# A change to a kernel

A Trainium2 kernel in Tile. Each change is traced through the code before it is run; then its result is given, and at the end why.

## The inputs

From the reference program:

~~~python
D_MODEL = 1024
BATCH = 1
SEQ = 256
DEPTH = 2
MLA_HEADS = 4
MLA_NOPE = 128
MLA_ROPE = 64
MLA_V = 128
Q_LORA = 256
KV_LORA = 128
ROPE_THETA = 10000.0
MLA_WIDTH = MLA_HEADS * MLA_V
RWKV_WIDTH = D_MODEL - MLA_WIDTH
RWKV_HEAD = 64
RWKV_HEADS = RWKV_WIDTH // RWKV_HEAD
DECAY_LORA = 64
AAA_LORA = 64
MV_LORA = 32
GATE_LORA = 128
D_FF_DENSE = 2816
N_EXPERTS = 8
TOP_K = 2
D_FF_EXPERT = 3584
Q_BLOCK = 128
NORM_EPS = 1e-6
GN_EPS = 64e-5
L2_EPS = 1e-12
N_DENSE = (DEPTH + 1) // 2
N_MOE = DEPTH // 2
N_VRES = DEPTH - 1
MLA_COLS = Q_LORA + KV_LORA + MLA_ROPE
RWKV_COLS = 3 * RWKV_WIDTH + DECAY_LORA + AAA_LORA + GATE_LORA
kernel_name = 'hybrid_mla_rwkv7_moe_adaln'
~~~

The reference program's inputs, by name, type and shape:

~~~text
x: float32 [1, 256, 1024]
c: float32 [1, 1024]
positions: int32 [1, 256]
w_ada: float32 [2, 1024, 6144]
b_ada: float32 [2, 6144]
g_norm_mix: float32 [2, 1024]
g_norm_ffn: float32 [2, 1024]
w_in: float32 [2, 1024, 2240]
w_in_vres: float32 [1, 1024, 32]
g_q_norm: float32 [2, 256]
w_uq: float32 [2, 256, 768]
g_kv_norm: float32 [2, 128]
w_ukv: float32 [2, 128, 1024]
g_attn_out: float32 [2, 512]
mu_shift: float32 [2, 1792]
mu_shift_vres: float32 [1, 32]
w0: float32 [2, 512]
w2: float32 [2, 64, 512]
a0: float32 [2, 512]
a2: float32 [2, 64, 512]
g2: float32 [2, 128, 512]
v0: float32 [1, 512]
v2: float32 [1, 32, 512]
k_k: float32 [2, 512]
k_a: float32 [2, 512]
r_k: float32 [2, 8, 64]
ln_x_w: float32 [2, 512]
ln_x_b: float32 [2, 512]
w_out: float32 [2, 1024, 1024]
w_ffn_gate: float32 [1, 1024, 2816]
w_ffn_up: float32 [1, 1024, 2816]
w_ffn_down: float32 [1, 2816, 1024]
w_router: float32 [1, 1024, 8]
b_router: float32 [1, 8]
w_exp_gate: float32 [1, 8, 1024, 3584]
w_exp_up: float32 [1, 8, 1024, 3584]
w_exp_down: float32 [1, 8, 3584, 1024]
g_final: float32 [1024]
~~~

## The kernel

This version passes the check below. Parts that the changes do not touch are left out, as marked.

~~~python
from contextlib import ExitStack
import numpy as np
import concourse.bacc as bacc
import concourse.bass as bass
import concourse.tile as tile
from concourse import mybir
from concourse._compat import with_exitstack
from concourse.bass_utils import run_bass_kernel_spmd
F32 = mybir.dt.float32
F32R = mybir.dt.float32r
I32 = mybir.dt.int32
U8 = mybir.dt.uint8
AF = mybir.ActivationFunctionType
OP = mybir.AluOpType
AX = mybir.AxisListType
PSUM = bass.MemoryType.PSUM
NOSYNC = mybir.DependencyInfo(mybir.DependencyClass.NoSync, mybir.DependencyReason.DATA)
P = 128
D = 1024
KD = D // P
S = 256
NH, HD = 8, 64
MH, NOPE, ROPE = 4, 128, 64
QL, KVL = 256, 128
FF, FE, NE = 2816, 3584, 8
EPS, GN_EPS, L2_EPS = 1e-6, 64e-5, 1e-12
KDEC = float(np.exp(np.float64(-0.5)))
SCALE = float((NOPE + ROPE) ** -0.5)
ROWS = dict(gmix=(0, 8), gffn=(8, 8), gq=(16, 2), gkv=(18, 1), gout=(19, 4), mu=(23, 15), a0=(38, 4),
            v0=(42, 4), kk=(46, 4), ka=(50, 4), rk=(54, 4), lnw=(58, 4), lnb=(62, 4))
NROWS = 66
TUNE = [
# ... lines 33 to 37 left out
NHALF = 8
NF1 = 10
NRAW = 5
NRAWX = 6
NTOP = 3
NLOW = 1
NSG = 4
NWARM = (2, 0, 5)
LEVELS = [1, 2, 4, 8, 16]
def shape_constants():
# ... lines 48 to 69 left out
    f["invf"] = np.tile(inv.astype(np.float32), 4)[:, None]
# ... lines 71 to 89 left out
def tile_trunk(ctx: ExitStack, tc: tile.TileContext, a, out, fo, mo):
    nc = tc.nc
    sync = nc.sync
    cst = ctx.enter_context(tc.tile_pool(name="cst", bufs=1))
    tiny = ctx.enter_context(tc.tile_pool(name="tiny", bufs=6))
    rawp = ctx.enter_context(tc.tile_pool(name="raw", bufs=NRAW))
    psp = ctx.enter_context(tc.tile_pool(name="psum", bufs=7, space=PSUM))
    midctx = ctx.enter_context(ExitStack())
    mid = midctx.enter_context(tc.tile_pool(name="mid", bufs=1))
    def bank(name="ps", bufs=None, dt=F32):
        return psp.tile([P, 512], dt, name=name, tag="ps", bufs=bufs)
    crow = cst.tile([8, P], F32, name="crow")
    sync.dma_start(crow, a["c"].rearrange("b (k p) -> (b k) p", p=P))
    c0, call = fo["blk"][0], sum(n for _, n in fo.values())
    cf, cf2 = cst.tile([P, c0], F32, name="cf"), mid.tile([P, call - c0], F32, name="cf2")
    C = {k: cf[:, o:o + n] if o < c0 else cf2[:, o - c0:o - c0 + n] for k, (o, n) in fo.items()}
    sync.dma_start(cf[:, 0:P], a["cf"][:, 0:P])
    prow = [mid.tile([NROWS, P], F32, name=f"prow{l}") for l in range(2)]
    sync.dma_start(prow[0], a["par"][0])
    x = cst.tile([P, 2, D], F32, name="x")
    cm = mid.tile([P, sum(n for _, n in mo.values())], U8, name="cm")
    M = {k: cm[:, o:o + n] for k, (o, n) in mo.items()}
    ident, ones = C["ident"], C["ones"]
    posi = mid.tile([P, S], I32, name="posi")
    def late_loads():
        sync.dma_start(cf[:, P:], a["cf"][:, P:c0])
        sync.dma_start(cf2, a["cf"][:, c0:])
        sync.dma_start(posi, bass.AP(tensor=a["positions"].tensor, offset=a["positions"].offset, ap=[[0, P], [1, S]]))
    power = cst.tile([P, 1], F32, name="power")
    nc.vector.memset(power, -0.5)
    def rsqrt(v, shape, add=0.0, mul=1.0):
        w = v
        if add:
            w = tiny.tile(shape, F32, name="rw", tag=f"rw{shape[1]}")
            nc.vector.tensor_scalar(w, v, mul, add, op0=OP.mult, op1=OP.add)
        y = tiny.tile(shape, F32, name="ry", tag=f"ry{shape[1]}")
# ... lines 126 to 128 left out
        t = tiny.tile(shape, F32, name="rt", tag=f"rt{shape[1]}")
        nc.vector.tensor_scalar(y.bitcast(I32), w.bitcast(I32), -0.5, float(0x5F3759DF),
                                op0=OP.mult, op1=OP.add)
        for _ in range(3):
# ... lines 133 to 136 left out
    def raw_tile():
        return rawp.tile([P, 2048], F32, name="raw", tag="raw")
    def mm(ps, w, x, start, stop, left):
        nc.tensor.matmul(ps, w if left else x, x if left else w, start=start, stop=stop)
    def products(steps, left=False):
        for ps, wh, wl, xh, xl, first, last in steps:
            mm(ps, wh, xh, first, False, left)
            mm(ps, wh, xl, False, False, left)
        for ps, wh, wl, xh, xl, first, last in steps:
            mm(ps, wl, xh, False, last, left)
    def behind(op, first):
        if first is not None:
            tc.add_manual_dep(op.ins, first.ins.name, NOSYNC, reason="order")
    def split(hi, lo, src, first=(None, None), pool=False):
        if pool:
            return nc.scalar.copy(hi, src), nc.gpsimd.tensor_sub(lo, src, hi.bitcast(F32))
        c = nc.scalar.copy(hi, src)
        behind(c, first[0])
        v = nc.vector.tensor_sub(lo, src, hi.bitcast(F32))
        behind(v, first[1])
        return c, v
    par = []
    def columns(l):
        pt = bank("pt")
        nc.tensor.transpose(pt[:, :NROWS], prow[l], ident[:NROWS, :NROWS])
        pc = cst.tile([P, NROWS], F32, name=f"par{l}")
        nc.vector.tensor_copy(pc, pt[:, :NROWS])
        par.append({k: pc[:, o:o + n] for k, (o, n) in ROWS.items()})
        omu = cst.tile([P, 15], F32, name=f"omu{l}")
        nc.vector.tensor_scalar(omu, par[l]["mu"], -1.0, 1.0, op0=OP.mult, op1=OP.add)
        oka = cst.tile([P, 4], F32, name=f"oka{l}")
        nc.vector.tensor_scalar(oka, par[l]["ka"], -1.0, 1.0, op0=OP.mult, op1=OP.add)
        par[l]["omu"], par[l]["oka"] = omu, oka
    pt = bank("pt")
    nc.tensor.transpose(pt[:, :8], crow, ident[:8, :8])
    ccol = cst.tile([P, 8], F32, name="ccol")
    nc.scalar.activation(ccol, pt[:, :8], AF.Sigmoid)
    nc.vector.tensor_tensor(ccol, ccol, pt[:, :8], op=OP.mult)
    condr = mid.tile([P, 8, 32], F32, name="condr")
    nc.vector.tensor_copy(condr, ccol[:, :, None].to_broadcast([P, 8, 32]))
    modT = [cst.tile([P, 48], F32, name=f"modT{l}") for l in range(2)]
    rows = {}
    def ada_block(l, blk, on_pe=False, raw_tile=raw_tile, first=None):
        ba = a["b_ada"]
        bb = mid.tile([P, 512], F32, name="bb", tag="bb", bufs=1)
        nc.gpsimd.dma_start(bb, bass.AP(tensor=ba.tensor, offset=ba.offset + l * 6 * D + blk * 2048,
                                        ap=[[512, 4], [0, 32], [1, 512]]))
        ps = acc = None
        for k in range(KD):
            raw = raw_tile()
            sync.dma_start(raw, a["w_ada"][l, k * P:(k + 1) * P, blk * 2048:(blk + 1) * 2048])
            if on_pe:
                ps = ps or psp.tile([P, 512], F32, name="ada", tag="ada", bufs=1)
# ... lines 190 to 203 left out
        if not on_pe:
            ps = psp.tile([P, 512], F32, name="ada", tag="ada", bufs=1)
# ... lines 206 to 208 left out
        if (l, blk) == (1, 2):
            ms = cst.tile([P, 512], F32, name=f"ms1{blk}")
        else:
            ms = mid.tile([P, 512], F32, name="ms", tag="ms", bufs=2)
# ... lines 213 to 220 left out
    def spread_rows(l, c, dst, put=nc.scalar.copy):
        ms, g0 = rows[l, c // 2], 2 * (c % 2)
        for n, g in enumerate((g0, g0 + 1)):
            pg = bank("pg")
            nc.tensor.matmul(pg, ones[32 * g:32 * g + 1, :], ms[32 * g:32 * g + 1, :], start=True, stop=True,
                             tile_position=(32 * g, 0))
            put(dst[n], pg)
    def gate_rows(l, which, gt=None):
        if gt is None:
            both = raw_tile()
            gt = [both[:, n * 512:(n + 1) * 512] for n in range(2)]
        spread_rows(l, 5 if which else 2, gt)
        return gt
    def run(*threads):
        live = [[gen, weight, 0.0] for gen, weight in threads]
        while live:
            for t in list(live):
                t[2] += t[1]
                while t[2] >= 1:
                    t[2] -= 1
                    try:
                        next(t[0])
                    except StopIteration:
                        live.remove(t)
                        break
    cosT = mid.tile([P, S], F32, name="cosT")
    sinT = mid.tile([P, S], F32, name="sinT")
    def rotary_tables(pool, first):
        ang = pool.tile([P, S], F32, name="ang", tag="f1", bufs=NF1)
        behind(nc.vector.tensor_copy(ang, posi), first)
        nc.vector.tensor_scalar(ang, ang, C["invf"], None, op0=OP.mult)
        k = pool.tile([P, S], F32, name="kturn", tag="f1", bufs=NF1)
# ... lines 253 to 266 left out
    def norm_of(i, junk, first=None, act=None):
        ss = tiny.tile([P, 2], F32, name="ss")
        for n in range(2):
            squared[0] = nc.scalar.activation(junk(), x[:, i, n * 512:n * 512 + 512], AF.Square, accum_out=ss[:, n:n + 1])
            behind(squared[0], act)
        w = tiny.tile([P, 1], F32, name="w")
        behind(nc.vector.tensor_scalar(w, ss[:, 0:1], ss[:, 1:2], EPS * D, op0=OP.add, op1=OP.add), first)
        return rsqrt(w, [P, 1])
    squared = [None]
    def scales(res, junk, acc=None, gt=None, late=False, first=(None, None)):
# ... lines 277 to 288 left out
    def modulation(l, which):
        sh0, sc0 = (0, 8) if which == 0 else (24, 32)
        am = tiny.tile([P, 8], F32, name="am")
        nc.vector.scalar_tensor_tensor(am, modT[l][:, sc0:sc0 + 8], 1.0, par[l]["gffn" if which else "gmix"],
                                       op0=OP.add, op1=OP.mult)
        return am, modT[l][:, sh0:sh0 + 8]
    def normed(i, rs, dst):
        for n in range(2):
            cs = slice(n * 512, n * 512 + 512)
            nc.vector.tensor_scalar(dst[:, cs], x[:, i, cs], rs[i], float(np.sqrt(D)), op0=OP.mult, op1=OP.mult)
        return dst
    def affine(q, dst, src, mul, add):
        if q % 2:
            return nc.scalar.activation(dst, src, AF.Identity, scale=mul, bias=add)
        return nc.vector.tensor_scalar(dst, src, mul, add, op0=OP.mult, op1=OP.add)
# ... lines 304 to 321 left out
    vkeep = mid.tile([P, 4, S], F32, name="vkeep")
    mark = {}
    def mixer(l, side, branch=()):
        pr, tune = par[l], TUNE[l]
        mp = ctx2.enter_context(tc.tile_pool(name=f"mix{l}", bufs=1, reuse_waits="tile"))
        mq = ctx2.enter_context(tc.tile_pool(name=f"few{l}", bufs=1, side="right", reuse_waits="tile"))
        def slot(shape, name, dt=F32):
            return mp.tile(shape, dt, name=name, tag="slot", bufs=tune["nslot"])
        def half(shape, name):
            return mp.tile(shape, F32, name=name, tag="half", bufs=NHALF)
        def f1(name, dt=F32):
            return mq.tile([P, S], dt, name=name, tag="f1", bufs=NF1)
# ... lines 334 to 372 left out
        rs, _ = scales(lambda: mq.tile([P, 512], F32, name="res", tag="cq"), lambda: half([P, 512], "junk"), *branch)
# ... lines 374 to 383 left out
        def late(dst, src):
            op = q2.dma_start(dst, src)
            if l:
                behind(op, mark["pool"])
# ... lines 388 to 394 left out
        ZA = [slot([P, 4, 2, P], f"ZA{i}") for i in range(2)]
# ... lines 396 to 399 left out
        def need(*keys):
            while not all(k in have for k in keys):
                yield
        def shift(ps, dst, m, n=P):
            pm = mq.tile([P, S + 1], F32, name="pm", tag="pm", bufs=3)
            nc.gpsimd.memset(pm[:n, 0:1], 0.0)
            nc.scalar.activation(pm[:n, 1:S + 1], ps, AF.Copy, scale=pr["mu"][:n, m:m + 1])
            nc.vector.scalar_tensor_tensor(dst, ps, pr["omu"][:n, m:m + 1], pm[:n, 0:S], op0=OP.mult, op1=OP.add)
# ... lines 408 to 411 left out
        cq = mq.tile([P, 2, S], F32, name="cq", tag="cq")
# ... lines 413 to 424 left out
            def plain(t, m, key):
                for j in range(4):
                    shift(next(tiles), t[:, j, :], m + j)
                    yield
                have.add(key)
# ... lines 430 to 450 left out
        def prepare():
            yield from need("wa")
            tw = mq.tile([65, S], F32, name="tw")
# ... lines 454 to 480 left out
            s0 = mp.tile([P, 4], F32, name="s0")
# ... lines 482 to 501 left out
            nr = mp.tile([P, 2, NH], F32, name="nr")
# ... lines 503 to 520 left out
            ZR = [slot([P, 4, 2, P], f"ZR{i}") for i in range(2)]
# ... lines 522 to 580 left out
        def cols(t, b, odd):
            return t.rearrange("p h (n two b) -> p h n two b", two=2, b=b)[:, :, :, odd, :]
        def sums(ps, terms, first, last):
            for q, term in enumerate(terms):
                for h in range(NH):
                    lhs, rhs = term(h)
                    nc.tensor.matmul(ps[:, h, :], lhs, rhs, start=first and q == 0 and h == 0,
                                     stop=last and q == len(terms) - 1, skip_group_check=True)
        def heads_bank(name):
            return bank(name).rearrange("p (h n) -> p h n", h=NH)
        def recurrence(i):
# ... lines 592 to 594 left out
            LT = product(Bt, ZA, i, M["mstrict"], f"LT{i}", nr)
            yield
            blocks = [slice(o, o + 32) for o in range(0, P, 32)]
            def tiles32(terms):
                ps = bank()[:, :NH * 32].rearrange("p (h n) -> p h n", h=NH)
                for h in range(NH):
                    for o, lhs, rhs in terms(h):
                        nc.tensor.matmul(ps[o, h, :], lhs, rhs, start=True, stop=True)
                return ps
            def diagonal(name):
                return mq.tile([P, NH, 32], F32, name=name, tag=name, bufs=2)
            Y = slot([P, NH, P], f"Y{i}")
# ... lines 607 to 614 left out
            for b in LEVELS[1:]:
                ps = tiles32(lambda h: [(r, LT[r, h, r], Xd[r, h, :]) for r in blocks])
                W = diagonal("Wd")
# ... lines 618 to 632 left out
            W = diagonal("Wd")
# ... lines 634 to 640 left out
            X, W = half([P, NH, 64], "X"), half([P, NH, 64], "W")
# ... lines 642 to 665 left out
            RK = product(Kt, ZR, i, M["mincl"], "RK")
            RB = product(Bt, ZR, i, M["mincl"], "RB")
# ... lines 668 to 676 left out
            U = half([P, NH, HD], "U")
            nc.vector.tensor_tensor(U, ps, nr[:, :, None].to_broadcast([P, NH, HD]), op=OP.mult)
            if i == 0:
# ... lines 680 to 693 left out
                zv["S"] = mp.tile([P, 4, HD], F32, name="S0")
# ... lines 695 to 703 left out
            sm = tiny.tile([P, NH], F32, name="sm")
# ... lines 705 to 710 left out
            sv_ = tiny.tile([P, NH], F32, name="sv_")
# ... lines 712 to 723 left out
            h_, l_ = (mp.tile([P, 4, P], F32R, name=nm, tag="half", bufs=NHALF) for nm in ("zh", "zl"))
# ... lines 725 to 727 left out
        def spread(col):
            pb = bank("pb")[:, :S]
            for i in range(2):
                dg = mq.tile([P, P], F32, name="dg", tag="dg", bufs=2)
                nc.vector.tensor_scalar(dg, ident, col[:, i:i + 1], None, op0=OP.mult)
                nc.tensor.matmul(pb[:, i * P:(i + 1) * P], ones, dg, start=True, stop=True)
            return pb
        def attention():
# ... lines 736 to 754 left out
            qs = tiny.tile([P, 2], F32, name="qs")
# ... lines 756 to 759 left out
            def rotate(src):
                ps = bank()[:, :S]
                nc.tensor.matmul(ps, C["rot"], src, start=True, stop=True)
                t = f1("rt_")
                nc.vector.tensor_mul(t, sinT, ps)
                nc.gpsimd.tensor_mul(src, src, cosT)
                return t
# ... lines 767 to 793 left out
            def plain_parts(h):
                kno, qn = f1("kno"), f1("qn")
                ps = bank()[:, :S]
                nc.tensor.matmul(ps, ukv[0][:, h * P:(h + 1) * P], ckv, start=True, stop=True)
                nc.scalar.copy(kno, ps)
                ps = bank()[:, :S]
                for k in range(2):
                    nc.tensor.matmul(ps, uqn[k][:, h * P:(h + 1) * P], cq[:, k, :], start=k == 0, stop=k == 1)
                nc.scalar.copy(qn, ps)
                nope[h] = kno, qn
# ... lines 804 to 807 left out
            def scores(h):
                scs = []
                kno, qn = nope.pop(h)
                for i in range(2):
# ... lines 812 to 820 left out
                    mx = tiny.tile([P, 1], F32, name="mx")
                    nc.vector.tensor_reduce(mx, sc[:, :n], axis=AX.X, op=OP.max, negate=True)
                    sm_ = tiny.tile([P, 1], F32, name="sm_")
                    nc.scalar.activation(sc[:, :n], sc[:, :n], AF.Exp, bias=mx, accum_out=sm_)
                    ri = tiny.tile([P, 1], F32, name="ri")
# ... lines 826 to 829 left out
            def values(h):
# ... lines 831 to 836 left out
                PT = mq.tile([P, 3 * P], F32, name="PT", tag="PT", bufs=2)
# ... lines 838 to 845 left out
            def squares(h, sq):
                for i in range(2):
                    nc.tensor.matmul(sow[:, i, :], sq[:, i * P:(i + 1) * P], ones[:, 0:64], start=h == 0 and i == 0,
                                     stop=h == MH - 1, skip_group_check=True)
# ... lines 850 to 870 left out
        def rsqrt_rows(st):
            v = tiny.tile([P, 2, 2], F32, name="lat")
            nc.vector.tensor_scalar(v[:, 0, :], st[:, 0, :], 1.0 / QL, None, op0=OP.mult)
            nc.vector.tensor_scalar(v[:, 1, :], st[:, 1, :], 1.0 / KVL, None, op0=OP.mult)
            y = rsqrt(v.rearrange("p w i -> p (w i)"), [P, 4], EPS)
            return y.rearrange("p (w i) -> p w i", w=2)
        def wout(g, k):
            if k % 2 == 0:
                zv["wout"] = raw_tile().rearrange("p (k n) -> p k n", k=2)
                r0 = g * 512 + k * P
                sync.dma_start(zv["wout"], a["w_out"][l, r0:r0 + 2 * P, :].rearrange("(k p) n -> p k n", p=P))
            whi, wlo = slot([P, D], "wohi", F32R), slot([P, D], "wolo", F32R)
            split(whi, wlo, zv["wout"][:, k % 2, :], pool=(4 * g + k) in tune["wp"])
            return whi, wlo
# ... lines 885 to 919 left out
    def dense_ffn(l, side, mix):
        fd = ctx2.enter_context(tc.tile_pool(name="ffndown", bufs=1, reuse_waits="tile"))
        fp = ctx2.enter_context(tc.tile_pool(name="ffn", bufs=1, reuse_waits="tile"))
        fr = ctx2.enter_context(tc.tile_pool(name="ffnraw", bufs=1, reuse_waits="tile"))
        fq = ctx2.enter_context(tc.tile_pool(name="start", bufs=1, side="right", reuse_waits="tile"))
        def raw_of(pool, tag, n):
            return lambda: pool.tile([P, 2048], F32, name=tag, tag=tag, bufs=n)
        down_raw, side_raw = raw_of(fd, "rawd", 2), raw_of(fr, "raws", 3)
        def slot(shape, name, dt=F32):
            return fp.tile(shape, dt, name=name, tag="slot", bufs=12)
        nt, lag, ends = FF // P, 2, []
        hid, raws, gates = {}, {}, []
        def up_weights(t, first=(None, None)):
# ... lines 933 to 941 left out
            for nm in ("w_ffn_gate", "w_ffn_up"):
                whi, wlo = (slot([P, KD, P], n_, F32R) if t else fq.tile([P, KD, P], F32R, name=n_, tag=n_, bufs=2)
# ... lines 944 to 949 left out
        rs, _ = scales(lambda: fq.tile([P, 512], F32, name="res", tag="res", bufs=2),
                    lambda: fq.tile([P, 512], F32, name="junk", tag="junk"), *mix)
        hh, hl, after = norm_T(slot, modulation(l, 1), rs)
        acc = [[bank("acc") for _ in range(2)] for _ in range(2)]
        def up(t):
            ps = bank().rearrange("p (w n) -> p w n", w=2)
            for w, (whi, wlo) in enumerate(up_weights(t, after if t < 4 else (None, None)) if t else first):
                products([(ps[:, w, :], whi[:, k, :], wlo[:, k, :], hh[k], hl[k], k == 0, k == KD - 1)
                          for k in range(KD)], True)
            sg = fp.tile([P, S], F32, name="sg", tag="sg", bufs=2)
            nc.scalar.activation(sg, ps[:, 0, :], AF.Silu)
            nc.vector.tensor_mul(sg, sg, ps[:, 1, :])
            h_ = fp.tile([P, S], F32R, name="hidh", tag="hidh", bufs=4)
            l_ = fp.tile([P, S], F32R, name="hidl", tag="hidl", bufs=4)
            split(h_, l_, sg)
            hid[t] = h_, l_
        def down(t):
            c, j = divmod(t, 4)
            if t % 2 == 0:
                raws["down"] = down_raw().rearrange("p (k n) -> p k n", k=2)
                sync.dma_start(raws["down"], a["w_ffn_down"][0, t * P:(t + 2) * P, :].rearrange("(k p) n -> p k n", p=P))
            whi, wlo = slot([P, D], "dhi", F32R), slot([P, D], "dlo", F32R)
            split(whi, wlo, raws["down"][:, t % 2, :])
            h_, l_ = hid.pop(t)
            steps = []
            for i in range(2):
                for n in range(2):
                    cs, ts = slice(n * 512, n * 512 + 512), slice(i * P, i * P + P)
                    steps.append((acc[i][n], whi[:, cs], wlo[:, cs], h_[:, ts], l_[:, ts], t == 0, t == nt - 1))
            if t < nt - lag:
                products(steps)
                return
            ends.extend(steps)
            if t == nt - 1:
                for o in range(4):
                    products(ends[o::4])
        def steps():
            for t in range(nt + lag):
                if t < nt:
                    up(t)
                if t == nt:
                    gates.append(gate_rows(l, 1))
                if t >= lag:
                    down(t - lag)
                yield
        def others():
            for args in side:
                yield from ada_block(*args, raw_tile=side_raw, first=after[1])
        run((steps(), 1), (others(), 1))
        return acc, gates[0]
    def moe(l, mix):
        ep = ctx2.enter_context(tc.tile_pool(name="moe", bufs=1, reuse_waits="tile"))
        eq = ctx2.enter_context(tc.tile_pool(name="ahead", bufs=1, side="right", reuse_waits="tile"))
        PARTS = ((0, 512), (4 * 512, 384))
        TG, CAP = 3, 96
        def sources():
            def ups(e, s):
                c0, n = PARTS[s]
                for nm in ("w_exp_gate", "w_exp_up"):
                    for k in range(KD):
                        yield a[nm][0, e, k * P:(k + 1) * P, c0:c0 + 4 * n].rearrange("(k p) n -> p k n", p=P)
            def downs(e, s):
                c0, n = PARTS[s]
                for r0 in range(c0, c0 + 4 * n, 2 * P):
                    yield a["w_exp_down"][0, e, r0:r0 + 2 * P, :].rearrange("(k p) n -> p k n", p=P)
            work = [(e, s) for e in range(NE) for s in range(2)]
            yield from ups(*work[0])
            for prev, cur in zip(work, work[1:]):
# ... lines 1018 to 1020 left out
        def ring():
            top = lambda: eq.tile([P, 2048], F32, name="rawt", tag="rawt", bufs=NTOP)
            low = lambda: ep.tile([P, 2048], F32, name="rawy", tag="rawy", bufs=NLOW)
            more = lambda: ep.tile([P, 2048], F32, name="rawx", tag="rawx", bufs=NRAWX)
            every = [top] * NTOP + [low] * NLOW + [raw_tile] * NRAW + [more] * NRAWX
            while True:
                for t in every:
                    yield t()
        src, rings, ahead = sources(), ring(), []
        def issue():
            w, t = next(src), next(rings)
            m, n = w.shape[1:]
            t = t[:, :m * n].rearrange("p (k n) -> p k n", k=m)
            sync.dma_start(t, w)
            return t
        def load():
            return ahead.pop(0) if ahead else issue()
        ahead += [issue() for _ in range(NTOP + 1 + NLOW)]
        wr = ep.tile([P, KD, NE], F32, name="wr")
        nc.gpsimd.dma_start(wr, a["w_router"][0].rearrange("(k p) n -> p k n", p=P))
        br = ep.tile([P, NE], F32, name="br")
        bra = a["b_router"]
        nc.gpsimd.dma_start(br, bass.AP(tensor=bra.tensor, offset=bra.offset, ap=[[0, P], [1, NE]]))
        def res():
            return ep.tile([P, 512], F32, name="res", tag="sg", bufs=NSG)
        def junk():
            return ep.tile([P, 512], F32, name="junk", tag="gf", bufs=2)
        _, added = scales(res, junk, *mix, late=True)
        rs = [norm_of(0, junk, added)]
        square0 = squared[0]
        rs.append(norm_of(1, junk, added))
        am, sh = modulation(l, 1)
        wams = ep.tile([P, 2, P], F32, name="wams", tag="ohg", bufs=2)
        wam, wsh = (wams[:, i, :KD * NE].rearrange("p (k e) -> p k e", k=KD) for i in range(2))
        bc3 = lambda t: t[:, :, None].to_broadcast([P, KD, NE])
        behind(nc.vector.scalar_tensor_tensor(wam, wr, float(np.sqrt(D)), bc3(am), op0=OP.mult, op1=OP.mult), added)
        behind(nc.vector.tensor_tensor(wsh, wr, bc3(sh), op=OP.mult), added)
        xn = ep.tile([P, 2, D], F32, name="xn")
        xT = [ep.tile([P, KD, P], F32, name=f"xT{i}", tag="hid", bufs=2) for i in range(2)]
        lgT = ep.tile([64, P], F32, name="lgT", tag="gf", bufs=2)
        nc.gpsimd.memset(lgT, 0.0)
        early = [None, None]
        for i in range(2):
            for g in range(2):
                pt = bank("pt")
                for q in range(4):
                    k = 4 * g + q
                    nc.tensor.transpose(pt[:, q * P:(q + 1) * P], x[:, i, k * P:(k + 1) * P], ident)
                e = int(i == 1 and g == 0)
                op = (nc.vector.tensor_copy if e else nc.scalar.copy)(xT[i][:, 4 * g:4 * g + 4, :],
                                                                      pt.rearrange("p (k n) -> p k n", k=4))
                behind(op, added if e else square0)
                early[e] = op
        for i in range(2):
            pe = bank("pe")[:64, :P]
            for k in range(KD):
                routed = nc.tensor.matmul(pe[32 * i:32 * i + NE, :], wam[:, k, :], xT[i][:, k, :], start=k == 0, stop=k == KD - 1)
            op = (nc.vector.tensor_copy if i else nc.scalar.copy)(lgT[32 * i:32 * i + NE, :], pe[32 * i:32 * i + NE, :])
            if i == 0:
                early[0] = op
        ws = ep.tile([P, NE], F32, name="ws")
        behind(nc.vector.tensor_reduce(ws, wsh.rearrange("p k e -> p e k"), axis=AX.X, op=OP.add), early[1])
        pb = bank("pb")[:, :NE]
        nc.tensor.matmul(pb, ones, ws, start=True, stop=True)
        lb = ep.tile([P, NE], F32, name="lb")
        behind(nc.vector.tensor_add(lb, br, pb), early[1])
        for i in range(2):
            nm = tiny.tile([P, 1], F32, name="nm")
            nc.vector.tensor_scalar(nm, rs[i], float(np.sqrt(D)), None, op0=OP.mult)
            behind(nc.scalar.activation(xn[:, i, :], x[:, i, :], AF.Copy, scale=nm), early[0])
        pl = bank("pl")[:, :64]
        nc.tensor.transpose(pl, lgT, ident[:64, :64])
        for _ in range(NWARM[2]):
            nc.tensor.matmul(bank("warm"), xn[:, 0, :P], xn[:, 0, :512], start=True, stop=True)
        pl = pl.rearrange("p (i e) -> p i e", i=2)[:, :, :NE]
        def small(name, w=NE):
            return ep.tile([P, 2, w], F32, name=name)
        def bc(t):
            return t.to_broadcast([P, 2, NE])
        lg = small("lg")
        for i in range(2):
            nc.vector.scalar_tensor_tensor(lg[:, i, :], pl[:, i, :], rs[i], lb, op0=OP.mult, op1=OP.add)
        masks, tops = [], []
        cur = lg
        for r in range(2):
# ... lines 1106 to 1110 left out
            nc.vector.tensor_reduce(fi, pos, axis=AX.X, op=OP.min)
            nc.vector.tensor_tensor(mk, C["iota8"][:, None, :].to_broadcast([P, 2, NE]), bc(fi), op=OP.is_equal)
            masks.append(mk)
            tops.append(top)
            if r == 0:
                cur = small("lg2")
                nc.vector.scalar_tensor_tensor(cur, mk, -3.0e38, lg, op0=OP.mult, op1=OP.add)
        sel = small("sel")
        nc.vector.tensor_add(sel, masks[0], masks[1])
        pp = bank("pl")[:, :16].rearrange("p (i e) -> p i e", i=2)
        nc.tensor.matmul(pp[:, 0, :], C["before"], sel[:, 0, :], start=True, stop=True)
        nc.tensor.matmul(pp[:, 1, :], C["before"], sel[:, 1, :], start=True, stop=False)
        nc.tensor.matmul(pp[:, 1, :], ones, sel[:, 0, :], start=False, stop=True)
        slot_of = small("slot")
        nc.vector.scalar_tensor_tensor(slot_of, pp, 1.0, sel, op0=OP.add, op1=OP.mult)
        e2, w1, w2_ = small("e2", 1), small("w1", 1), small("w2", 1)
        nc.vector.tensor_sub(e2, tops[1], tops[0])
# ... lines 1128 to 1132 left out
        def gather(e):
            oh = ep.tile([P, 2, CAP], F32, name="oh", tag="oh", bufs=1)
            for i in range(2):
                sel_ = nc.vector.tensor_scalar(oh[:, i, :], C["iota"][:, :CAP], slot_of[:, i, e:e + 1], None, op0=OP.is_equal)
            g = gs[e] = ep.tile([P, KD, CAP], F32, name="g", tag="g", bufs=2)
            for k0 in range(0, KD, 4):
                ps = bank()[:, :4 * CAP].rearrange("p (k n) -> p k n", k=4)
                for k in range(4):
# ... lines 1141 to 1147 left out
        def way_back(e):
            ohT = st[e] = ep.tile([P, TG, S], F32, name="ohT", tag="ohT", bufs=2)
            pt = [bank("pt").rearrange("p (t n) -> p t n", t=2) for _ in range(2)]
            for i in range(2):
                oh = ep.tile([P, TG, 4, 32], F32, name="ohg", tag="ohg", bufs=2)
                nc.vector.tensor_scalar(oh, C["iota"][:, :CAP].rearrange("p (t n) -> p t n", t=TG)[:, :, None, :].to_broadcast([P, TG, 4, 32]),
                                        slot_of[:, i, e:e + 1], G[:, i, e:e + 1], op0=OP.is_equal, op1=OP.mult)
                for t in range(TG):
                    nc.tensor.transpose(pt[t // 2][:, t % 2, i * P:(i + 1) * P], oh[:, t].rearrange("p q n -> p (q n)"), ident)
            nc.scalar.copy(ohT[:, 0:2, :], pt[0])
            nc.vector.tensor_copy(ohT[:, 2, :], pt[1][:, 0, :])
        def up(e, s):
            n, g, pss = PARTS[s][1], gs[e], []
            for w in range(2):
                ps = [bank("up") for _ in range(TG)]
                for k in range(KD):
                    raw = load()[:, 0]
                    for t in range(TG):
                        for j in range(4):
                            nc.tensor.matmul(ps[t][32 * j:32 * j + 32, :n], g[:, k, 32 * t:32 * t + 32], raw[:, j * n:(j + 1) * n],
                                             start=k == 0, stop=k == KD - 1)
                pss.append(ps)
            return pss
        def product_of(s, pss):
            n, out = PARTS[s][1], []
            for t in range(TG):
                sg = ep.tile([P, 512], F32, name="sg", tag="sg", bufs=NSG)[:, :n]
                nc.scalar.activation(sg, pss[0][t][:, :n], AF.Silu)
                nc.vector.tensor_mul(sg, sg, pss[1][t][:, :n])
                out.append(sg)
            return out
        def hidden(s, sgs):
            nb = PARTS[s][1] // P
            hid = ep.tile([P, TG, 4, P], F32, name="hid", tag="hid", bufs=2)
            for t in range(TG):
                pt = bank("pt")
                for b in range(nb):
                    nc.tensor.transpose(pt[:, b * P:(b + 1) * P], sgs[t][:, b * P:(b + 1) * P], ident)
                (nc.vector.tensor_copy if t == 1 else nc.scalar.copy)(hid[:, t, :nb].rearrange("p b n -> p (b n)"), pt[:, :nb * P])
            return hid
        def down(s, hid, acc):
            nb = PARTS[s][1] // P
            for m in range(4 * nb):
                if m % 2 == 0:
                    raw = load()
                j, b = divmod(m, nb)
                for t in range(TG):
                    for q in range(4):
                        nc.tensor.matmul(acc[t][32 * q:32 * q + 32, :], hid[:, t, b, 32 * j:32 * j + 32], raw[:, m % 2, 256 * q:256 * q + 256],
                                         start=s == 0 and m == 0 and t != 1, stop=s == 1 and m == 4 * nb - 1, skip_group_check=True)
        def scatter(e, acc):
            ohT, end = st.pop(e), e == NE - 1
            y = ep.tile([P, TG, 256], F32, name="y", tag="y", bufs=1)
            if end:
                nc.vector.tensor_tensor(y[:, 0:2, :], acc[0], gq[0][:, None, :].to_broadcast([P, 2, 256]), op=OP.mult)
                nc.vector.tensor_tensor(y[:, 2, :], acc[1], gq[0], op=OP.mult)
            else:
                nc.scalar.copy(y[:, 0:2, :], acc[0])
                nc.vector.tensor_copy(y[:, 2, :], acc[1])
            if e == 0:
                fas.append(ep.tile([P, 2, D], F32, name="fa"))
            to = x if end else fas[0]
            for ts in ([0], [1]) if end else ([0, 1],):
                sc = [bank("sc")[:, :256 * len(ts)].rearrange("p (i n) -> p i n", i=len(ts)) for _ in range(4)]
                for i in ts:
                    for t in range(TG):
                        for q in range(4):
                            r = slice(32 * q, 32 * q + 32)
                            nc.tensor.matmul(sc[q][:, i - ts[0], :], ohT[r, t, i * P:(i + 1) * P], y[r, t, :],
                                             start=t == 0 and i == ts[0], stop=t == TG - 1, skip_group_check=True)
                for q in range(4):
                    dst = to[:, ts[0]:ts[-1] + 1, 256 * q:256 * q + 256]
                    if e == 0:
                        nc.vector.tensor_copy(dst, sc[q])
                    else:
                        nc.vector.tensor_add(dst, dst, sc[q])
                if end:
                    finish(ts[0])
        def prepare_end():
            gates.extend(gate_rows(l, 1, [ep.tile([P, 512], F32, name="gate", tag="gf", bufs=2) for _ in range(2)]))
            fa = fas[0]
            for i in range(2):
                for n in range(2):
                    cs = slice(n * 512, n * 512 + 512)
                    nc.gpsimd.tensor_mul(fa[:, i, cs], fa[:, i, cs], gates[n])
                    nc.gpsimd.tensor_add(x[:, i, cs], x[:, i, cs], fa[:, i, cs])
            pg, ms, g0 = bank("pg")[:, :256], rows[l, 2], 2
            for q in range(4):
                r, o = 32 * (g0 + q // 2), 256 * (q % 2)
                nc.tensor.matmul(pg[32 * q:32 * q + 32, :], ones[r:r + 1, 0:32], ms[r:r + 1, o:o + 256], start=True, stop=True,
                                 tile_position=(r, 32 * q))
            gq.append(ep.tile([P, 256], F32, name="gq"))
            nc.scalar.copy(gq[0], pg)
            gf.append(ep.tile([P, D], F32, name="gfin"))
            g = a["g_final"]
            nc.gpsimd.dma_start(gf[0], bass.AP(tensor=g.tensor, offset=g.offset, ap=[[0, P], [1, D]]))
            nc.gpsimd.tensor_scalar(gf[0], gf[0], float(np.sqrt(D)), None, op0=OP.mult)
        def finish(i):
            if not y:
                y.append(raw_tile().rearrange("p (i n) -> p i n", i=2))
            r = norm_of(i, res)
            for n in range(2):
                cs = slice(n * 512, n * 512 + 512)
                if n:
                    nc.scalar.activation(y[0][:, i, cs], x[:, i, cs], AF.Copy, scale=r)
                    nc.gpsimd.tensor_mul(y[0][:, i, cs], y[0][:, i, cs], gf[0][:, cs])
                else:
                    nc.vector.scalar_tensor_tensor(y[0][:, i, cs], x[:, i, cs], r, gf[0][:, cs], op0=OP.mult, op1=OP.mult)
            sync.dma_start(out[0, i * P:(i + 1) * P, :], y[0][:, i, :])
        gates, gf, gq, y = [], [], [], []
        after = gather(0)
# ... lines 1259 to 1264 left out
        no = ep.tile([P, 1], F32, name="no")
        nc.vector.tensor_reduce(no, Go.rearrange("p i e -> p (i e)"), axis=AX.X, op=OP.add)
        nc.vector.tensor_mul(Go, Go, G)
        pn = bank("pl")[:, :1]
        nc.tensor.matmul(pn, ones, no, start=True, stop=True)
        noi = ep.tile([P, 1], I32, name="noi")
        nc.vector.tensor_copy(noi, pn)
        def accumulators():
            both, one = bank("acc").rearrange("p (t n) -> p t n", t=2), psp.tile([P, 256], F32, name="acc2", tag="ada", bufs=1)
            return (both, one), [both[:, 0, :], both[:, 1, :], one]
        accs, prev = None, None
        for e, s in [(e, s) for e in range(NE) for s in range(2)] + [(None, None)]:
            if e is not None:
                sgs = product_of(s, up(e, s))
            if (e, s) == (0, 0):
                way_back(0)
            if prev:
                pe, ps_, hid = prev
                if ps_ == 0:
                    accs = accumulators()
                down(ps_, hid, accs[1])
            if e is not None:
                nxt = (e, s, hidden(s, sgs))
                if s == 0 and e + 1 < NE:
                    gather(e + 1)
                    way_back(e + 1)
            if prev and ps_ == 1:
                scatter(pe, accs[0])
            if (e, s) == (NE - 1, 0):
                prepare_end()
            prev = nxt
        over = nc.values_load(noi[0:1, 0:1], min_val=0, max_val=2 * S)
        with tc.If(over > 0):
            hTs = [ep.tile([P, 4, S], F32, name="hT", tag="hid", bufs=2) for _ in range(2)]
            hT = [hTs[k // 4][:, k % 4, :] for k in range(KD)]
            for k in range(KD):
                pt = bank("pt")[:, :S]
                for i in range(2):
                    nc.tensor.transpose(pt[:, i * P:(i + 1) * P], xn[:, i, k * P:(k + 1) * P], ident)
                nc.vector.tensor_scalar(hT[k], pt, am[:, k:k + 1], sh[:, k:k + 1], op0=OP.mult, op1=OP.add)
            with tc.For_i(0, NE, 1) as e:
                gc = ep.tile([P, 2], F32, name="gc")
                nc.vector.tensor_copy(gc, Go[:, :, bass.ds(e, 1)].rearrange("p i o -> p (i o)"))
                acc = [[bank("acc") for _ in range(2)] for _ in range(2)]
                for c in range(FE // 512):
                    raws = []
                    for nm in ("w_exp_gate", "w_exp_up"):
                        for g in range(2):
                            raw = next(rings).rearrange("p (k n) -> p k n", k=4)
                            sync.dma_start(raw, a[nm][0, bass.ds(e, 1), g * 512:(g + 1) * 512, c * 512:(c + 1) * 512]
                                           .rearrange("o (k p) n -> p (o k) n", p=P))
                            raws.append(raw)
                    rawd = []
                    for g in range(2):
                        raw = next(rings).rearrange("p (k n) -> p k n", k=2)
                        sync.dma_start(raw, a["w_exp_down"][0, bass.ds(e, 1), c * 512 + g * 256:c * 512 + (g + 1) * 256, :]
                                       .rearrange("o (k p) n -> p (o k) n", p=P))
                        rawd.append(raw)
                    for j in range(4):
                        ps = bank().rearrange("p (w n) -> p w n", w=2)
                        for w in range(2):
                            for k in range(KD):
                                nc.tensor.matmul(ps[:, w, :], raws[2 * w + k // 4][:, k % 4, j * P:(j + 1) * P], hT[k],
                                                 start=k == 0, stop=k == KD - 1)
                        sg = ep.tile([P, S], F32, name="sgo", tag="sg", bufs=NSG)
                        nc.scalar.activation(sg, ps[:, 0, :], AF.Silu)
                        nc.vector.tensor_mul(sg, sg, ps[:, 1, :])
                        for i in range(2):
                            for n in range(2):
                                nc.tensor.matmul(acc[i][n], sg[:, i * P:(i + 1) * P], rawd[j // 2][:, j % 2, n * 512:(n + 1) * 512],
                                                 start=c == 0 and j == 0, stop=c == FE // 512 - 1 and j == 3)
                for i in range(2):
                    for n in range(2):
# ... lines 1338 to 1344 left out
    for _ in range(4):
# ... lines 1346 to 1349 left out
    acc = None
    for l in range(2):
        with ExitStack() as ctx2:
            def side(need):
                yield from need(TUNE[l]["side"])
                for blk in (1, 2):
                    yield from ada_block(l, blk, first=mark.get("level4"))
                if l == 0:
                    columns(1)
# ... lines 1359 to 1365 left out
def layout(inputs):
# ... lines 1367 to 1369 left out
    for l in range(2):
        rows = {"gmix": n["g_norm_mix"][l], "gffn": n["g_norm_ffn"][l], "gq": n["g_q_norm"][l],
# ... lines 1372 to 1374 left out
                "rk": n["r_k"][l], "lnw": n["ln_x_w"][l], "lnb": n["ln_x_b"][l]}
        par.append(np.concatenate([np.reshape(rows[k], (-1, P)) for k in ROWS]))
    arrays = {k: n[k] for k in ("x", "c", "positions", "w_ada", "b_ada", "w_in", "w_in_vres", "w_uq", "w_ukv", "w0", "w2",
                                "a2", "g2", "v2", "w_out", "w_ffn_gate", "w_ffn_up", "w_ffn_down", "w_router", "b_router",
# ... lines 1379 to 1383 left out
def kernel(**inputs):
    arrays, fo, mo = layout(inputs)
    nc = bacc.Bacc("TRN2", target_bir_lowering=False, num_devices=1)
    aps = {k: nc.dram_tensor(f"in_{k}_dram", v.shape, mybir.dt.from_np(v.dtype), kind="ExternalInput").ap()
           for k, v in arrays.items()}
    out = nc.dram_tensor("out_0_dram", (1, S, D), F32, kind="ExternalOutput").ap()
    with tile.TileContext(nc) as tc:
        tile_trunk(tc, aps, out, fo, mo)
    r = run_bass_kernel_spmd(nc, [{f"in_{k}_dram": v for k, v in arrays.items()}], core_ids=[0])
    return r.results[0]["out_0_dram"]
~~~

## The check

Each version is built for the chip and then run in the instruction-level simulator with its race detector on. The run must end, and the outputs must be finite and agree with the reference within bounds. A version can fail by a data race, a semaphore race, a deadlock, NaN or inf, wrong values, a read of memory that it has not written, or a refusal by the build. The simulator fills memory that was never written with NaN and refuses most reads of bytes that still belong to an earlier tile. Tile gives a tile its slot at its first write; tiles of one tag take their slots in the order in which the code first writes them, while other ready work may be reordered; a deadlock over slots is found when the kernel is built. The race detector takes semaphore waits and drains, with what follows from them, as order. Queue order serves between TensorE's matmuls and transposes, except in the row-tile case below; on another engine it does not order a compute instruction's write after an earlier compute instruction's read, whatever the distance. It also counts as data races, when nothing orders them, two engines on one PSUM bank and 32-partition quadrant, reads included; two matmuls from different row tiles of one tiling mode into one bank and quadrant; and two Pool instructions in which different Q7 cores both read or both write the same 16 partitions, the cores being counted from each operand's start partition. A wait on an engine's compute instruction covers its earlier compute instructions. Most reads of SBUF or PSUM bytes last written under another tensor's name are refused, padding included.

## Change 1, to the kernel above

~~~diff
--- before.py
+++ after.py
@@ -1156,16 +1156,30 @@
                     nc.tensor.transpose(pt[t // 2][:, t % 2, i * P:(i + 1) * P], oh[:, t].rearrange("p q n -> p (q n)"), ident)
             nc.scalar.copy(ohT[:, 0:2, :], pt[0])
             nc.vector.tensor_copy(ohT[:, 2, :], pt[1][:, 0, :])
+        none = ep.tile([P, 512], F32R, name="none")
+        nc.gpsimd.memset(none.bitcast(F32), 0.0)
+        def third(e, out):
+            for arm in tc.Switch({mybir.EngineType.PE: fews[e]}, 2):
+                if arm == 0:
+                    yield 2
+                elif out is not None:
+                    nc.tensor.matmul(out, none[:, :P], none[:, :out.shape[-1]], start=True, stop=True, skip_group_check=True)
         def up(e, s):
             n, g, pss = PARTS[s][1], gs[e], []
             for w in range(2):
                 ps = [bank("up") for _ in range(TG)]
+                raws = []
+                def products(t, k):
+                    for j in range(4):
+                        nc.tensor.matmul(ps[t][32 * j:32 * j + 32, :n], g[:, k, 32 * t:32 * t + 32], raws[k][:, j * n:(j + 1) * n],
+                                         start=k == 0, stop=k == KD - 1)
                 for k in range(KD):
-                    raw = load()[:, 0]
-                    for t in range(TG):
-                        for j in range(4):
-                            nc.tensor.matmul(ps[t][32 * j:32 * j + 32, :n], g[:, k, 32 * t:32 * t + 32], raw[:, j * n:(j + 1) * n],
-                                             start=k == 0, stop=k == KD - 1)
+                    raws.append(load()[:, 0])
+                    for t in range(2):
+                        products(t, k)
+                for t in third(e, ps[2][:, :n]):
+                    for k in range(KD):
+                        products(t, k)
                 pss.append(ps)
             return pss
         def product_of(s, pss):
@@ -1185,16 +1199,21 @@
                     nc.tensor.transpose(pt[:, b * P:(b + 1) * P], sgs[t][:, b * P:(b + 1) * P], ident)
                 (nc.vector.tensor_copy if t == 1 else nc.scalar.copy)(hid[:, t, :nb].rearrange("p b n -> p (b n)"), pt[:, :nb * P])
             return hid
-        def down(s, hid, acc):
-            nb = PARTS[s][1] // P
+        def down(e, s, hid, acc):
+            nb, raws = PARTS[s][1] // P, []
+            def products(t, m):
+                j, b = divmod(m, nb)
+                for q in range(4):
+                    nc.tensor.matmul(acc[t][32 * q:32 * q + 32, :], hid[:, t, b, 32 * j:32 * j + 32], raws[m // 2][:, m % 2, 256 * q:256 * q + 256],
+                                     start=s == 0 and m == 0 and t != 1, stop=s == 1 and m == 4 * nb - 1, skip_group_check=True)
             for m in range(4 * nb):
                 if m % 2 == 0:
-                    raw = load()
-                j, b = divmod(m, nb)
-                for t in range(TG):
-                    for q in range(4):
-                        nc.tensor.matmul(acc[t][32 * q:32 * q + 32, :], hid[:, t, b, 32 * j:32 * j + 32], raw[:, m % 2, 256 * q:256 * q + 256],
-                                         start=s == 0 and m == 0 and t != 1, stop=s == 1 and m == 4 * nb - 1, skip_group_check=True)
+                    raws.append(load())
+                for t in range(2):
+                    products(t, m)
+            for t in third(e, acc[2] if s == 0 else None):
+                for m in range(4 * nb):
+                    products(t, m)
         def scatter(e, acc):
             ohT, end = st.pop(e), e == NE - 1
             y = ep.tile([P, TG, 256], F32, name="y", tag="y", bufs=1)
@@ -1265,10 +1284,15 @@
         no = ep.tile([P, 1], F32, name="no")
         nc.vector.tensor_reduce(no, Go.rearrange("p i e -> p (i e)"), axis=AX.X, op=OP.add)
         nc.vector.tensor_mul(Go, Go, G)
-        pn = bank("pl")[:, :1]
-        nc.tensor.matmul(pn, ones, no, start=True, stop=True)
+        pn = bank("pl")[:, :1 + NE]
+        nc.tensor.matmul(pn[:, :1], ones, no, start=True, stop=True)
+        for i in range(2):
+            nc.tensor.matmul(pn[:, 1:], ones, sel[:, i, :], start=i == 0, stop=i == 1)
         noi = ep.tile([P, 1], I32, name="noi")
-        nc.vector.tensor_copy(noi, pn)
+        nc.vector.tensor_copy(noi, pn[:, :1])
+        few = ep.tile([P, NE], I32, name="few")
+        nc.vector.tensor_scalar(few, pn[:, 1:], 64.5, None, op0=OP.is_le)
+        _, fews = nc.values_load_multi_w_load_instructions(few[0:1, :], [mybir.EngineType.PE], min_val=0, max_val=1)
         def accumulators():
             both, one = bank("acc").rearrange("p (t n) -> p t n", t=2), psp.tile([P, 256], F32, name="acc2", tag="ada", bufs=1)
             return (both, one), [both[:, 0, :], both[:, 1, :], one]
@@ -1282,7 +1306,7 @@
                 pe, ps_, hid = prev
                 if ps_ == 0:
                     accs = accumulators()
-                down(ps_, hid, accs[1])
+                down(pe, ps_, hid, accs[1])
             if e is not None:
                 nxt = (e, s, hidden(s, sgs))
                 if s == 0 and e + 1 < NE:
~~~

### Trace

1. The hunks, in order.
- Hunk 1: a new SBUF tile `none` [128, 512] F32R in `ep`, zeroed by a GpSimd memset through an F32 view. New generator `third` with a PE-only `tc.Switch` on `fews[e]`. `up` keeps all 8 `raws` and moves t = 2 into the switch. It touches "ps" banks named `up` and the tags rawt, rawy, raw, rawx.
- Hunk 2: `down` takes `e`, keeps its `raws`, and moves t = 2 (`acc2`, tag "ada") into the switch.
- Hunk 3: `pn` grows to 9 columns, two count matmuls are added, plus `few` (I32) and a PE register load of 8 values.
- Hunk 4: the call passes `pe`.

2. The counts. `pn[:, :1]` is written with start=True, then `pn[:, 1:]` with `start=i == 0`. Does the second start harm column 0? The Trainium skill, PSUM — Partial Sum Buffer, states that a first matmul clears the written-bits of the bank and leaves the data. Column 0's group is already complete, so its value stays. Trip i = 0 overwrites columns 1 to 8 and trip i = 1 adds, which gives tokens per expert. Both readers of `pn` run on VectorE. `few` is 1 where the count is at most 64.5, and an I32 output into SBUF is a legal conversion of 0.0 or 1.0.

3. Arm meaning. Index 0 (count above 64) yields t = 2 and runs the products. Index 1 runs the zero matmul. `slot_of` is (earlier tokens + 1) × sel, so slots reach the count if `C["iota"]` starts at 1. Group t = 2 covers columns 64 to 95 of `oh`, that is slots 65 to 96, and those are empty when the count is at most 64. If iota started at 0, slot 64 would fall in group 2 and a count of exactly 64 would be lost. The table is built in lines left out of shape_constants. The printed `+1.0` with `* sel` makes 0 mean "not chosen", which fits a table from 1.

4. Generator and loop. `yield 2` sits inside the arm 0 iteration, so the caller's products are traced while arm 0 is open. Resuming the generator then traces arm 1 and ends the switch. The mean count is 512/8 = 64, so both arms are likely to run across the experts. `fews` is assigned before the main loop, and so before the first `up`.

5. Values in arm 1. In `up`, `none[:, :P]` and `none[:, :n]` give zeros to `ps[2][:, :n]` on all 128 partitions, with n = 512 or 384, which fits one bank. Silu(0) × 0 = 0, so `hid[:, 2]` is zero and written in the `nb` blocks that `down` may read. In `down` with s = 0, `acc[2]` [128, 256] gets zeros with start=True. With s = 1, `out` is None, the arm is empty, and `acc2` keeps its zeros for `scatter`. `both` still gets start only at t = 0, m = 0 on each quadrant, and t = 1 overwrites on cleared bits, in the same order as before. `acc2` is a separate bank, so its later start clears nothing of `both`. The values close.

6. Raw slots. The ring order is 3 top, 1 low, 5 raw, 6 more, 15 in all, and each tag has as many bufs as places. Tile n therefore needs tile n−15 released. `ahead` creates tiles 0 to 4. For e = 0: w = 0 uses tiles 0 to 7, released at its switch. w = 1 uses 8 to 15, and tile 15 needs tile 0, released at the earlier switch. The (0, 1) ups use 16 to 31. `down` for s = 0 takes 16/2 = 8 tiles and for s = 1 takes 6. At most 8 tiles are held per switch, and tile n−15 always lies before the current group's first tile, since a group spans 7 positions. The "raw" tag is also used by `finish`, after the last group. The loads do not wait on a later switch, so no cycle forms here.

7. PSUM slots. "ps" has 7 bufs. `up` holds 6 banks until `product_of`. From (0, 1) onward `both` stays live from the s = 0 `down` to `scatter`. Trip (1, 0): `both` is live, plus 6 `up` banks, making 7, before and after the change. The third bank of each w is now first written inside the switch. For w = 1 it is the seventh slot, which needs the earlier `pt` and `sc` banks released. Their readers are VectorE and ScalarE instructions fed by matmuls traced earlier, none behind the switch. `pn` is freed once `few` is written, which precedes every switch. The count fits with no spare slot.

8. First write in two arms. `ps[2]` and `acc2` are first written in arm 0 or in arm 1, and their readers on ScalarE and VectorE are outside a switch dispatched on PE alone. The arms hold 32 matmuls against 1 in `up`, and 64 or 48 against 1 or 0 in `down`. The waits of the SP loads on released raws, and of the readers on PE, must be met on either path. The semaphore counts are generated by the builder and cannot be traced from printed lines. The Trainium skill does not say how such a switch is balanced. In arm 1 the raws' last readers are the t = 0, 1 products, which precede the switch on PE.

9. The operand `none`. Its only writer is `nc.gpsimd.memset(none.bitcast(F32), 0.0)`, under the same tensor name, covering all 512 columns, so no unwritten byte is read. GpSimd on SBUF is legal. The matmul reads it as F32R. Elsewhere F32R tiles are written through their F32R view: `nc.scalar.copy(hi, src)`, `tensor_sub(lo, ...)`. Here the producer writes plain F32. The Trainium skill, DMA: Bandwidth & Descriptors, treats a float32r destination as a cast, so the format counts as distinct from F32. Whether the builder refuses an F32R matmul operand whose producer wrote F32 is not stated. Zero has the same bits in either format, so values are safe. Both operands share the dtype, K = 128, M = 128, N ≤ 512.

10. Tiling mode. The zero matmul uses the full array, while its neighbours use column tiles with K = 128 in `up`. In `down`, `hid[:, t, b, 32*j:32*j+32]` also spans 128 partitions. No row tiles are involved, so PE queue order serves between them.

11. Space. `none` adds 2048 bytes per partition and `few` 32. The total cannot be formed, because tiles in left-out lines are missing. The mixed ring with `NLOW = 1` suggests a tight budget, so overflow stays possible. PE holds up to 8 registers for `fews` in the loop.

12. Weighing. No race, slot cycle or value fault follows from the printed lines. The open risks are at build time: the F32-written F32R operand, 2 KiB more SBUF, and tiles first written inside switch arms. None is certain. The riskiest new access is the read of `ps[2]` and `acc2` when the products are skipped, closed by the `nc.tensor.matmul(out, none[:, :P], ...start=True` line. A pass is forecast narrowly, with a build refusal next.

Verdict before the run: it passes the check (chance of passing: 52 in 100).

### Result

The version passed the check. It also gave the right result on a Trainium2 chip.

## Why change 1 passed

A near version read memory that it had not written, or went out of bounds:

~~~text
RuntimeError: Attempt to read data for psum tensor up_7591 (id: 350) accessed memory that's potentially conflicting with
  - warm_7427 (line 100, id: 343)
~~~

From that version to this one:

~~~diff
--- before.py
+++ after.py
@@ -1157,8 +1157,12 @@
             nc.scalar.copy(ohT[:, 0:2, :], pt[0])
             nc.vector.tensor_copy(ohT[:, 2, :], pt[1][:, 0, :])
-        def third(e):
+        none = ep.tile([P, 512], F32R, name="none")
+        nc.gpsimd.memset(none.bitcast(F32), 0.0)
+        def third(e, out):
             for arm in tc.Switch({mybir.EngineType.PE: fews[e]}, 2):
                 if arm == 0:
                     yield 2
+                elif out is not None:
+                    nc.tensor.matmul(out, none[:, :P], none[:, :out.shape[-1]], start=True, stop=True, skip_group_check=True)
         def up(e, s):
             n, g, pss = PARTS[s][1], gs[e], []
@@ -1174,5 +1178,5 @@
                     for t in range(2):
                         products(t, k)
-                for t in third(e):
+                for t in third(e, ps[2][:, :n]):
                     for k in range(KD):
                         products(t, k)
@@ -1208,5 +1212,5 @@
                 for t in range(2):
                     products(t, m)
-            for t in third(e):
+            for t in third(e, acc[2] if s == 0 else None):
                 for m in range(4 * nb):
                     products(t, m)
@@ -1225,14 +1229,10 @@
             for ts in ([0], [1]) if end else ([0, 1],):
                 sc = [bank("sc")[:, :256 * len(ts)].rearrange("p (i n) -> p i n", i=len(ts)) for _ in range(4)]
-                def products(t):
-                    for i in ts:
+                for i in ts:
+                    for t in range(TG):
                         for q in range(4):
                             r = slice(32 * q, 32 * q + 32)
                             nc.tensor.matmul(sc[q][:, i - ts[0], :], ohT[r, t, i * P:(i + 1) * P], y[r, t, :],
                                              start=t == 0 and i == ts[0], stop=t == TG - 1, skip_group_check=True)
-                for t in range(2):
-                    products(t)
-                for t in third(e):
-                    products(t)
                 for q in range(4):
                     dst = to[:, ts[0]:ts[-1] + 1, 256 * q:256 * q + 256]
~~~

The weakest place is the arm of `third` that skips the t = 2 products. `product_of` reads `pss[0][t][:, :n]` and `pss[1][t][:, :n]` for all three t outside the switch, so the third `up` bank must be written on both paths. The line `nc.tensor.matmul(out, none[:, :P], none[:, :out.shape[-1]], start=True, stop=True, skip_group_check=True)` does that: called with `ps[2][:, :n]`, it writes zeros over 128 partitions and 512 or 384 columns under the tile's own name. In `down`, `acc[2] if s == 0 else None` zeroes `acc2` once, and the empty arm at s = 1 leaves those zeros for `scatter`.

The near version's `third(e)` had no `elif` arm. Its message shows a read of `up_7591` on bytes that conflict with `warm_7427`, the earlier tile from `bank("warm")` under the same tag "ps". The reader is not named; it is likely the Silu or the `tensor_mul` on t = 2 in `product_of`. The deciding rule is the check's, confirmed by the message: most reads of bytes last written under another tensor's name are refused. The original kernel was protected because `for t in range(TG)` wrote all three banks unconditionally. A version with only `acc[2]` left unwritten is not run.

The trace in hindsight. The forecast was right. Step 5 decided it by showing that the zero matmul writes `ps[2][:, :n]` and `acc2` on the skipping arm; step 12 named the same line. Step 6 is true in "(0, 1) ups use 16 to 31": `ring()` also serves the downs, which `sources` orders in left-out lines, yet those 16 loads do precede the first `down`, so the count stands on the printed loop. Step 3 rested on the left-out iota table, step 8 on the builder's balancing of the switch, step 11 on left-out tiles. The pass settles that the build accepts the F32-written F32R `none`, the added 2048 bytes, and first writes inside switch arms.

To carry over. When matmuls into a PSUM tile move into one arm of a run-time switch while its readers stay outside, check that every other arm writes the same partitions and columns under that tile's name, or that they were already written under that name earlier on every path, with a value that the later steps can carry.
